# A change to a kernel

A Trainium2 kernel in Tile. Each change is traced through the code before it is run; then its result is given, and at the end why.

## The inputs

From the reference program:

~~~python
D_MODEL = 1024
BATCH = 1
SEQ = 1024
DEPTH = 1
FOX_HEADS = 8
FOX_DIM = 64
FOX_W = FOX_HEADS * FOX_DIM
DSA_HEADS = 8
DSA_DIM = 64
DSA_W = DSA_HEADS * DSA_DIM
IDX_HEADS = 8
IDX_DIM = 64
TOPK_MAX = 256
D_FF = 2816
QB = 128
ALPHA = (2.0 * DEPTH) ** 0.25
BETA = (8.0 * DEPTH) ** -0.25
LN_EPS = 1e-5
NEG_INF = -1e30
IDX_SCALE = (IDX_HEADS ** -0.5) * (IDX_DIM ** -0.5)
IN_WIDTHS = (FOX_W, FOX_W, FOX_W, FOX_HEADS,
             DSA_W, DSA_W, DSA_W, IDX_HEADS * IDX_DIM, IDX_DIM, IDX_HEADS,
             D_MODEL, D_MODEL)
IN_SCALES = (1.0, 1.0, BETA, 1.0,
             1.0, 1.0, BETA, 1.0, 1.0, 1.0,
             1.0, 1.0)
N_IN = sum(IN_WIDTHS)
kernel_name = "fox_dsa_gated_hybrid_deepnorm"
_drawn_inputs = setup_inputs
def setup_inputs(seed: int = 0) -> dict:
    key = jax.random.key(seed)
    keys = jax.random.split(key, 32)
    f32 = jnp.float32
    def nrm(k, shape, fan_in, scale=1.0):
        return jax.random.normal(k, shape, f32) * (scale * fan_in ** -0.5)
    x = jax.random.normal(keys[0], (BATCH, SEQ, D_MODEL), f32)
    in_keys = jax.random.split(keys[1], len(IN_WIDTHS))
    w_in = jnp.concatenate(
        [nrm(kk, (DEPTH, D_MODEL, w), D_MODEL, s)
         for kk, w, s in zip(in_keys, IN_WIDTHS, IN_SCALES)], axis=-1)
    b_forget = jax.random.uniform(keys[2], (DEPTH, FOX_HEADS), f32, 1.0, 6.0)
    w_branch_a = nrm(keys[3], (DEPTH, FOX_W, D_MODEL), FOX_W)
    w_branch_b = nrm(keys[4], (DEPTH, DSA_W, D_MODEL), DSA_W)
    w_out = nrm(keys[5], (DEPTH, D_MODEL, D_MODEL), D_MODEL, BETA)
    ln1_g = 1.0 + 0.02 * jax.random.normal(keys[6], (DEPTH, D_MODEL), f32)
    ln1_b = 0.02 * jax.random.normal(keys[7], (DEPTH, D_MODEL), f32)
    w_ffn_in = nrm(keys[8], (DEPTH, D_MODEL, 2 * D_FF), D_MODEL, BETA)
    w_ffn_out = nrm(keys[9], (DEPTH, D_FF, D_MODEL), D_FF, BETA)
    ln2_g = 1.0 + 0.02 * jax.random.normal(keys[10], (DEPTH, D_MODEL), f32)
    ln2_b = 0.02 * jax.random.normal(keys[11], (DEPTH, D_MODEL), f32)
    return {"x": x, "w_in": w_in, "b_forget": b_forget,
            "w_branch_a": w_branch_a, "w_branch_b": w_branch_b, "w_out": w_out,
            "ln1_g": ln1_g, "ln1_b": ln1_b,
            "w_ffn_in": w_ffn_in, "w_ffn_out": w_ffn_out,
            "ln2_g": ln2_g, "ln2_b": ln2_b}
def setup_inputs(seed=0):
    import zlib
    import numpy as np
    out = dict(_drawn_inputs(seed))
    spreads = {}
    factors = {'ln1_g': 2.732, 'ln1_b': 2.854, 'ln2_g': 2.926, 'ln2_b': 2.83}
    for name, (base, spread) in spreads.items():
        noise = np.random.default_rng([zlib.crc32(name.encode()), seed]).standard_normal(out[name].shape)
        drawn = base * np.exp(spread * noise) if base else spread * noise
        out[name] = __import__('jax').numpy.asarray(drawn.astype(out[name].dtype))
    for name, factor in factors.items():
        out[name] = (out[name] * factor).astype(out[name].dtype)
    return out
~~~

## The kernel

This version passes the check below.

~~~python
from contextlib import ExitStack
import concourse.bass as bass
import concourse.tile as tile
from concourse import mybir
from concourse._compat import with_exitstack
F32 = mybir.dt.float32
F32R = mybir.dt.float32r
BF = mybir.dt.bfloat16
I32 = mybir.dt.int32
AF = mybir.ActivationFunctionType
OP = mybir.AluOpType
AX = mybir.AxisListType
PS = bass.MemoryType.PSUM
DR = bass.MemoryType.DRAM
L = 1024
D = 1024
KT = 8
H = 8
NB = 8
FC = 22
ALPHA = 2.0 ** 0.25
LN_EPS = 1e-5
NEG = -1e30
SENT = -3e38
IDX_SCALE = (8 ** -0.5) * (64 ** -0.5)
C_FQ, C_FK, C_DQ, C_DK, C_IQ, C_GA, C_GB, C_MISC = 0, 4, 8, 12, 16, 20, 28, 36
@with_exitstack
def trunk_kernel(ctx: ExitStack, tc: tile.TileContext, xT, xn, wt, wv, wbr, wout, wfi, wfo,
                 lnp, bf, alq, alk, out):
    nc = tc.nc
    te, dve, act, pool, sp = nc.tensor, nc.vector, nc.scalar, nc.gpsimd, nc.sync
    def open_pool(name, bufs=1, **kw):
        s = ExitStack()
        p = s.enter_context(tc.tile_pool(name=name, bufs=bufs, reuse_waits="tile", **kw))
        return p, s
    cst, _c = open_pool("cst")
    ctx.enter_context(_c)
    dram, _d = open_pool("dram", space=DR)
    ctx.enter_context(_d)
    xm, _x = open_pool("xm")
    ctx.enter_context(_x)
    wp, _w = open_pool("wp")
    ctx.enter_context(_w)
    def f(ap):
        return ap.bitcast(F32)
    jp = wp.tile([128, 128], I32, name="jp", tag="wraw", bufs=2)
    pool.iota(jp, pattern=[[1, 128]], base=0, channel_multiplier=-1)
    identf = cst.tile([128, 128], F32, name="identf")
    dve.tensor_scalar(identf, jp, 0.0, None, op0=OP.is_equal)
    identb = cst.tile([128, 128], BF, name="identb")
    dve.tensor_copy(identb, identf)
    cmask = cst.tile([128, 128], BF, name="cmask")
    dve.tensor_scalar(cmask, jp, 0.0, NEG, op0=OP.is_gt, op1=OP.mult)
    sgn = cst.tile([128, 6, 8], F32, name="sgn")
    wab = cst.tile([128, 6, 8], F32, name="wab")
    epsb = cst.tile([128, 1], F32, name="epsb")
    dve.memset(epsb, LN_EPS)
    def load_w(src, hi=None, lo=None):
        raw = wp.tile([128, 1024], F32, name="wraw", tag="wraw", bufs=2)
        sp.dma_start(raw, src)
        if hi is None:
            hi = wp.tile([128, 1024], F32R, name="whi", tag="whi", bufs=2)
            lo = wp.tile([128, 1024], F32R, name="wlo", tag="wlo", bufs=2)
        act.activation(hi, raw, AF.Copy)
        pool.tensor_tensor(lo, raw, f(hi), op=OP.subtract)
        return hi, lo
    def mm3(ps, terms):
        n = len(terms)
        for i, (ah, al, bh, bl) in enumerate(terms):
            te.matmul(ps, ah, bh, start=(i == 0), stop=False)
            te.matmul(ps, al, bh, start=False, stop=False)
            te.matmul(ps, ah, bl, start=False, stop=(i == n - 1))
    XH = [xm.tile([128, KT, 512], F32R, name=f"xh{h}", tag="x", bufs=4) for h in range(2)]
    XL = [xm.tile([128, KT, 512], F32R, name=f"xl{h}", tag="x", bufs=4) for h in range(2)]
    def proj_half(ps, w, half, m=128, c0=0, n=512):
        hi, lo = w
        mm3(ps, [(hi[:, k * 128:k * 128 + m], lo[:, k * 128:k * 128 + m],
                  XH[half][:, k, c0:c0 + n], XL[half][:, k, c0:c0 + n]) for k in range(KT)])
    psA, _psA = open_pool("psA", space=PS)
    def ps_mm():
        return psA.tile([128, 512], F32, name="mm", tag="mm", bufs=1)
    def ps_s():
        return psA.tile([128, 2, 512], F32, name="S", tag="S", bufs=2)
    vdr = [dram.tile([H, 128, NB, 128], F32, name=f"vdr{b}") for b in range(2)]
    odr = [dram.tile([4, 128, L], F32, name=f"odr{b}") for b in range(2)]
    gdr = [dram.tile([8, 128, L], F32, name=f"gdr{b}") for b in range(2)]
    mdr = dram.tile([8, 128, L], F32, name="mdr")
    fbd = dram.tile([H, 8, L], F32, name="fbd")
    ald = dram.tile([H, 2, L], F32, name="ald")
    alkd = dram.tile([2, L], F32, name="alkd")
    mk, _mk = open_pool("mk")
    SM = {i: mk.tile([128, 128 * (i + 1)], F32, name=f"sm{i}") for i in range(2, 8)}
    stk, _stk = open_pool("stk")
    idx, _idx = open_pool("idx")
    rawm = wp.tile([128, 1024], F32, name="wraw", tag="wraw", bufs=2)
    sp.dma_start(rawm, wt[C_MISC])
    for k in range(KT):
        xr = idx.tile([128, L], F32, name="xr", tag="t4", bufs=4)
        sp.dma_start(xr, xT[k])
        for h in range(2):
            s = slice(h * 512, h * 512 + 512)
            act.activation(XH[h][:, k, :], xr[:, s], AF.Copy)
            dve.tensor_tensor(XL[h][:, k, :], xr[:, s], f(XH[h][:, k, :]), op=OP.subtract)
        if k == 0:
            whm = wp.tile([128, 1024], F32R, name="whi", tag="whi", bufs=2)
            wlm = wp.tile([128, 1024], F32R, name="wlo", tag="wlo", bufs=2)
            act.activation(whm, rawm, AF.Copy)
            pool.tensor_tensor(wlm, rawm, f(whm), op=OP.subtract)
    ik1 = idx.tile([128, L], F32R, name="ik1")
    ik2 = idx.tile([128, L], F32R, name="ik2")
    iwT = idx.tile([8, L], F32, name="iwT")
    bft = cst.tile([128, 1], F32, name="bft")
    sp.dma_start(bft[32:40], bf)
    z = idx.tile([128, L], F32, name="z", tag="t4", bufs=4)
    for h in range(2):
        s = slice(h * 512, h * 512 + 512)
        ps = ps_mm()
        proj_half(ps, (whm, wlm), h)
        act.activation(ik1[64:128, s], ps[64:128], AF.Copy)
        dve.tensor_tensor(ik2[64:128, s], ps[64:128], f(ik1[64:128, s]), op=OP.subtract)
        act.activation(iwT[0:8, s], ps[0:8], AF.Copy, scale=IDX_SCALE)
        dve.tensor_scalar(z[32:40, s], ps[32:40], bft[32:40], None, op0=OP.add)
    sp.dma_start(f(ik1[0:64]), f(ik1[64:128]))
    sp.dma_start(f(ik2[0:64]), f(ik2[64:128]))
    pw = psA.tile([128, 6, 8], F32, name="pw", tag="T", bufs=2)
    for b in range(6):
        te.transpose(pw[:, b, :], iwT[0:8, (b + 2) * 128:(b + 3) * 128], identf[0:8, 0:8])
    act.activation(wab, pw, AF.Abs)
    act.activation(sgn, pw, AF.Sign)
    R = slice(32, 40)
    def t4(name):
        return idx.tile([128, L], F32, name=name, tag="t4", bufs=4)
    e = t4("e")
    act.activation(e[R], z[R], AF.Abs)
    act.activation(e[R], e[R], AF.Exp, scale=-1.0)
    u = t4("u")
    dve.tensor_scalar(u[R], e[R], 1.0, None, op0=OP.add)
    ln = t4("ln")
    act.activation(ln[R], u[R], AF.Ln)
    dve.scalar_tensor_tensor(e[R], u[R], 1.0, e[R], op0=OP.subtract, op1=OP.subtract)
    act.activation(u[R], ln[R], AF.Exp, scale=-1.0)
    dve.tensor_tensor(e[R], e[R], u[R], op=OP.mult)
    dve.tensor_tensor(ln[R], ln[R], e[R], op=OP.subtract)
    dve.scalar_tensor_tensor(z[R], z[R], 0.0, ln[R], op0=OP.min, op1=OP.subtract)
    one = idx.tile([128, 128], F32, name="one")
    dve.memset(one, 1.0)
    cs = e
    for b in range(NB):
        s = slice(b * 128, b * 128 + 128)
        dve.tensor_tensor_scan(cs[R, s], one[R], z[R, s], 0.0, op0=OP.mult, op1=OP.add)
    tot = cst.tile([128, NB], F32, name="tot")
    off = cst.tile([128, NB], F32, name="off")
    dve.tensor_copy(tot[R], cs[R].rearrange("p (b t) -> p b t", b=NB)[:, :, 127])
    dve.tensor_tensor_scan(off[R], one[R, :NB], tot[R], 0.0, op0=OP.mult, op1=OP.add)
    dve.tensor_tensor(off[R], off[R], tot[R], op=OP.subtract)
    dve.tensor_tensor(cs[R].rearrange("p (b t) -> p b t", b=NB),
                      cs[R].rearrange("p (b t) -> p b t", b=NB),
                      off[R][:, :, None].to_broadcast([8, NB, 128]), op=OP.add)
    rr = [idx.tile([128, L], F32R, name=f"rr{i}", tag="t4", bufs=4) for i in range(2)]
    act.activation(rr[0][R], cs[R], AF.Copy)
    dve.tensor_tensor(rr[1][R], cs[R], f(rr[0][R]), op=OP.subtract)
    sp.dma_start(fbd[:, 0, :], f(rr[0][R]))
    sp.dma_start(fbd[:, 1, :], f(rr[1][R]))
    r2 = [idx.tile([128, L], F32R, name=f"r2{i}", tag="t4", bufs=4) for i in range(2)]
    for i in range(2):
        act.activation(r2[i][R], f(rr[i][R]), AF.Copy, scale=-1.0)
        sp.dma_start(fbd[:, 6 + i, :], f(r2[i][R]))
    on = idx.tile([128, L], F32R, name="on", tag="t4", bufs=4)
    act.activation(on[R], cs[R], AF.Copy, scale=0.0, bias=1.0)
    for r in (2, 3, 4, 5):
        sp.dma_start(fbd[:, r, :], f(on[R]))
    ar = idx.tile([128, L], F32, name="ar", tag="t4", bufs=4)
    sp.dma_start(ar[0:16], alq)
    sp.dma_start(ar[32:34], alk)
    arr = idx.tile([128, L], F32R, name="arr", tag="t4", bufs=4)
    act.activation(arr[0:16], ar[0:16], AF.Copy)
    act.activation(arr[32:34], ar[32:34], AF.Copy)
    sp.dma_start(ald.rearrange("h r t -> (h r) t"), f(arr[0:16]))
    sp.dma_start(alkd, f(arr[32:34]))
    for c in range(4):
        w = load_w(wt[C_IQ + c])
        iq = [idx.tile([128, 768], F32R, name="iq", tag="iq", bufs=4) for _ in range(2)]
        for q, (half, c0, n, d0) in enumerate(((0, 256, 256, 0), (1, 0, 512, 256))):
            ps = ps_mm()
            proj_half(ps[:, :n], w, half, c0=c0, n=n)
            for a in range(2):
                src = ps[a * 64:a * 64 + 64, :n]
                t = iq[a][:, d0:d0 + n]
                act.activation(t[0:64], src, AF.Copy)
                dve.tensor_tensor(t[64:128], src, f(t[0:64]), op=OP.subtract)
        for a in range(2):
            h = 2 * c + a
            for i in range(2, 8):
                n = 128 * (i + 1)
                nch = 1 if n <= 512 else 2
                m = n // nch
                S = ps_s()
                lq = iq[a][:, (i - 2) * 128:(i - 1) * 128]
                for x in range(nch):
                    te.matmul(S[:, x, :m], lq, ik1[:, x * m:x * m + m], start=True, stop=False)
                    te.matmul(S[:, x, :m], lq, ik2[:, x * m:x * m + m], start=False, stop=True)
                r = idx.tile([128, L], F32, name="r", tag="r", bufs=3)
                rv = r[:, :n].rearrange("p (a b) -> p a b", a=nch)
                act.activation(rv, S[:, :nch, :m], AF.Relu, scale=wab[:, i - 2, h:h + 1])
                if h == 0:
                    dve.tensor_scalar(SM[i], r[:, :n], sgn[:, i - 2, h:h + 1], None, op0=OP.mult)
                else:
                    dve.scalar_tensor_tensor(SM[i], r[:, :n], sgn[:, i - 2, h:h + 1], SM[i],
                                             op0=OP.mult, op1=OP.add)
    for i in range(2, 8):
        dg = SM[i][:, i * 128:]
        pool.affine_select(dg, dg, pattern=[[-1, 128]], base=0, channel_multiplier=1,
                           compare_op=OP.is_ge, fill=NEG)
    _idx.close()
    def topk(i):
        for _ in range(32):
            m8 = mk.tile([128, 8], F32, name="m8", tag="m8", bufs=2)
            dve.max(m8, SM[i])
            dve.match_replace(SM[i], m8, SM[i], SENT)
        dve.tensor_scalar(SM[i], SM[i], SENT, NEG, op0=OP.not_equal, op1=OP.mult)
    def v_proj(br):
        vw, _vw = open_pool("vw")
        for g in range(2):
            raw = vw.tile([128, KT, 256], F32, name="vraw", tag="vraw", bufs=1)
            sp.dma_start(raw, wv[br * 2 + g])
            vh = vw.tile([128, KT, 256], F32R, name="vh", tag="vh", bufs=1)
            vl = vw.tile([128, KT, 256], F32R, name="vl", tag="vl", bufs=1)
            for k in range(0, KT, 4):
                act.activation(vh[:, k:k + 4], raw[:, k:k + 4], AF.Copy)
                pool.tensor_tensor(vl[:, k:k + 4], raw[:, k:k + 4], f(vh[:, k:k + 4]), op=OP.subtract)
            for t in range(NB):
                half, c0 = divmod(t * 128, 512)
                ps = ps_mm()[:, :256]
                mm3(ps, [(XH[half][:, k, c0:c0 + 128], XL[half][:, k, c0:c0 + 128], vh[:, k], vl[:, k])
                         for k in range(KT)])
                st = vw.tile([128, 4, 128], F32R, name="vst", tag="vst", bufs=3)
                pv = ps.rearrange("p (h d) -> p h d", h=4)
                act.activation(st[:, :, 0:64], pv, AF.Copy)
                dve.tensor_tensor(st[:, :, 64:128], pv, f(st[:, :, 0:64]), op=OP.subtract)
                sp.dma_start(vdr[br][g * 4:g * 4 + 4, :, t, :].rearrange("h p c -> p h c"), f(st))
        _vw.close()
    def gate(br, c, at):
        w = load_w(wt[(C_GA, C_GB)[br] + c])
        g = at.tile([128, L], F32, name="g", tag="og", bufs=3)
        for h in range(2):
            ps = ps_mm()
            proj_half(ps, w, h)
            act.activation(g[:, h * 512:h * 512 + 512], ps, AF.Tanh, scale=0.5)
        sp.dma_start(gdr[br][c], g)
    def head(br, at, a, Q1, K1, Q2, K2, nb, V, o):
        for G in range(4):
            P = []
            for i in (2 * G, 2 * G + 1):
                n = 128 * (i + 1)
                nn = max(n, 256)
                nch = 1 if n <= 512 else 2
                m = nn // nch
                S = ps_s()
                qs = slice(i * 128, i * 128 + 128)
                diag = br == 0 or i < 2
                d0 = i * 128 - (nch - 1) * m
                for x in range(nch):
                    ks = slice(x * m, x * m + m)
                    te.matmul(S[:, x, :m], Q1[:, qs], K1[:, ks], start=True, stop=False)
                    if diag and x == nch - 1:
                        te.matmul(S[:, x, d0:d0 + 128], identb, cmask, start=False, stop=False)
                    te.matmul(S[:, x, :m], Q2[:64 + nb, qs], K2[:64 + nb, ks], start=False, stop=True)
                m = n // nch
                Sv = S[:, :nch, :m]
                p = at.tile([128, L], F32, name="p", tag="p", bufs=4)[:, :n]
                pv = p.rearrange("p (a b) -> p a b", a=nch)
                st = at.tile([128, 4], F32, name="st", tag="st", bufs=6)
                if diag:
                    dve.tensor_reduce(st[:, 1:2], Sv, axis=AX.XY, op=OP.max, negate=True)
                    act.activation(pv, Sv, AF.Exp, bias=st[:, 1:2], accum_out=st[:, 2:3])
                else:
                    dve.tensor_tensor_reduce(pv, Sv, SM[i].rearrange("p (a b) -> p a b", a=nch), 1.0, SENT,
                                             op0=OP.add, op1=OP.max, accum_out=st[:, 0:1])
                    dve.tensor_scalar(st[:, 1:2], st[:, 0:1], -1.0, None, op0=OP.mult)
                    act.activation(p, p, AF.Exp, bias=st[:, 1:2], accum_out=st[:, 2:3])
                dve.reciprocal(st[:, 3:4], st[:, 2:3])
                pool.tensor_scalar(p, p, st[:, 3:4], 1.0, op0=OP.mult, op1=OP.mult)
                P.append(p)
            O = psA.tile([128, 256], F32, name="O", tag="O", bufs=1)
            for y in range(G + 1):
                T = psA.tile([128, 512], F32, name="T", tag="T", bufs=2)
                ph = at.tile([128, 512], F32R, name="ph", tag="ph", bufs=4)
                pl = at.tile([128, 512], F32R, name="pl", tag="pl", bufs=4)
                last = y == G
                blocks = [(1, 0, 0), (2, 0, 1), (3, 1, 1)] if last else \
                    [(0, 0, 0), (1, 0, 1), (2, 1, 0), (3, 1, 1)]
                if last:
                    blocks = [(2, 0, 0), (3, 0, 1), (1, 1, 1)]
                    c = 128
                    pool.memset(f(ph[:, 0:128]), 0.0)
                    pool.memset(f(pl[:, 0:128]), 0.0)
                else:
                    c = 0
                for s, jj, qq in blocks:
                    j = 2 * y + jj
                    te.transpose(T[:, s * 128:s * 128 + 128], P[qq][:, j * 128:j * 128 + 128], identf)
                act.activation(ph[:, c:], T[:, c:], AF.Copy)
                dve.tensor_tensor(pl[:, c:], T[:, c:], f(ph[:, c:]), op=OP.subtract)
                for jj in range(2):
                    j = 2 * y + jj
                    r0 = ((1 - jj) if last else jj) * 256
                    te.matmul(O, V[:, j, :], ph[:, r0:r0 + 256], start=(j == 0), stop=False)
                    te.matmul(O, V[:, j, :], pl[:, r0:r0 + 256], start=False, stop=(last and jj == 1))
            tmp = at.tile([64, 256], F32, name="tmp", tag="tmp", bufs=1)
            act.activation(tmp, O[64:128], AF.Copy)
            dve.tensor_tensor(o[a * 64:a * 64 + 64, G * 256:G * 256 + 256], O[0:64], tmp, op=OP.add)
    def attention(br):
        at, _at = open_pool(f"at{br}")
        qc, kc = ((C_FQ, C_FK), (C_DQ, C_DK))[br]
        nb = 4 if br == 0 else 2
        for pr in range(4):
            wq = load_w(wt[qc + pr])
            wk = load_w(wt[kc + pr])
            T = []
            for a in range(2):
                T.append([stk.tile([128, L], F32R, name=nm, tag=nm, bufs=3) for nm in ("Q1", "K1", "Q2", "K2")])
            for h in range(2):
                s = slice(h * 512, h * 512 + 512)
                ps = ps_mm()
                proj_half(ps, wq, h)
                for a in range(2):
                    Q1 = T[a][0]
                    src = ps[a * 64:a * 64 + 64]
                    act.activation(Q1[0:64, s], src, AF.Copy, scale=0.125)
                    dve.scalar_tensor_tensor(Q1[64:128, s], src, 0.125, f(Q1[0:64, s]),
                                             op0=OP.mult, op1=OP.subtract)
            for h in range(2):
                s = slice(h * 512, h * 512 + 512)
                ps = ps_mm()
                proj_half(ps, wk, h)
                for a in range(2):
                    K1, K2 = T[a][1], T[a][3]
                    src = ps[a * 64:a * 64 + 64]
                    act.activation(K1[0:64, s], src, AF.Copy)
                    dve.tensor_tensor(K2[0:64, s], src, f(K1[0:64, s]), op=OP.subtract)
            o = at.tile([128, L], F32, name="o", tag="og", bufs=3)
            for a in range(2):
                hd = 2 * pr + a
                Q1, K1, Q2, K2 = T[a]
                sp.dma_start(f(Q2[0:64]), f(Q1[0:64]))
                sp.dma_start(f(K1[64:128]), f(K1[0:64]))
                if br == 0:
                    sp.dma_start(f(Q2[64:68]), fbd[hd, 0:4])
                    sp.dma_start(f(K2[64:68]), fbd[hd, 4:8])
                else:
                    sp.dma_start(f(Q2[64:66]), ald[hd])
                    sp.dma_start(f(K2[64:66]), alkd)
                V = at.tile([128, NB, 128], F32R, name="V", tag="V", bufs=2)
                sp.dma_start(f(V), vdr[br][hd])
                head(br, at, a, Q1, K1, Q2, K2, nb, V, o)
            sp.dma_start(odr[br][pr], o)
            for c in (2 * pr, 2 * pr + 1):
                gate(br, c, at)
        _at.close()
    def branch(br, psum, emit):
        bp, _bp = open_pool(f"bp{br}")
        oh, ol = [], []
        for k in range(4):
            raw = bp.tile([128, L], F32, name="oraw", tag="oraw", bufs=2)
            sp.dma_start(raw, odr[br][k])
            oh.append(bp.tile([128, L], F32R, name=f"oh{k}"))
            ol.append(bp.tile([128, L], F32R, name=f"ol{k}"))
            act.activation(oh[k], raw, AF.Copy)
            dve.tensor_tensor(ol[k], raw, f(oh[k]), op=OP.subtract)
        for c in range(8):
            if c % 2 == 0:
                wh, wl = load_w(wbr[br, c // 2])
            g = bp.tile([128, L], F32, name="g", tag="g", bufs=2)
            sp.dma_start(g, gdr[br][c])
            ps = psum()
            for h in range(2):
                s = slice(h * 512, h * 512 + 512)
                b0 = (c % 2) * 512
                mm3(ps[:, h, :], [(wh[:, b0 + k * 128:b0 + k * 128 + 128], wl[:, b0 + k * 128:b0 + k * 128 + 128],
                                   oh[k][:, s], ol[k][:, s]) for k in range(4)])
            dve.scalar_tensor_tensor(g.rearrange("p (a b) -> p a b", a=2), g.rearrange("p (a b) -> p a b", a=2),
                                     1.0, ps, op0=OP.add, op1=OP.mult)
            emit(c, g, bp)
        _bp.close()
    v_proj(0)
    attention(0)
    for i in range(2, 8):
        topk(i)
    branch(0, ps_s, lambda c, g, bp: sp.dma_start(mdr[c], g))
    v_proj(1)
    attention(1)
    _stk.close()
    _mk.close()
    wo, _wo = open_pool("wo")
    WOH, WOL = [], []
    for k in range(KT):
        WOH.append(wo.tile([128, D], F32R, name=f"woh{k}"))
        WOL.append(wo.tile([128, D], F32R, name=f"wol{k}"))
    MH = [xm.tile([128, KT, 512], F32R, name=f"mh{h}", tag="x", bufs=4) for h in range(2)]
    ML = [xm.tile([128, KT, 512], F32R, name=f"ml{h}", tag="x", bufs=4) for h in range(2)]
    def emit_b(c, g, bp):
        m = bp.tile([128, L], F32, name="m", tag="m", bufs=1)
        sp.dma_start(m, mdr[c])
        pool.tensor_tensor(g, g, m, op=OP.add)
        for h in range(2):
            s = slice(h * 512, h * 512 + 512)
            act.activation(MH[h][:, c], g[:, s], AF.Copy, scale=0.5)
            dve.scalar_tensor_tensor(ML[h][:, c], g[:, s], 0.5, f(MH[h][:, c]), op0=OP.mult, op1=OP.subtract)
    branch(1, ps_s, emit_b)
    for k in range(KT):
        load_w(wout[k * 128:k * 128 + 128], WOH[k], WOL[k])
    _psA.close()
    fin, _fin = open_pool("fin", side="right")
    ctx.enter_context(_fin)
    Y = [fin.tile([128, D], F32, name=f"y{t}") for t in range(NB)]
    for t in range(NB):
        sp.dma_start(Y[t], xn[t * 128:t * 128 + 128])
    def ln_vec(i):
        v = fin.tile([128, D], F32, name=f"ln{i}", tag=f"ln{i % 2}")
        sp.dma_start(v, lnp[i:i + 1].to_broadcast([128, D]))
        return v
    def layer_norm(y, g, b):
        bs = fin.tile([128, 2, 6], F32, name="bs", tag="bs", bufs=2)
        for h in range(2):
            dve.bn_stats(bs[:, h, :], y[:, h * 512:h * 512 + 512])
        mv = fin.tile([128, 6], F32, name="mv", tag="mv", bufs=2)
        dve.bn_aggr(mv[:, 0:2], bs)
        act.activation(mv[:, 2:3], mv[:, 1:2], AF.Sqrt, bias=epsb)
        dve.reciprocal(mv[:, 3:4], mv[:, 2:3])
        dve.tensor_scalar(mv[:, 4:5], mv[:, 1:2], LN_EPS, mv[:, 3:4], op0=OP.add, op1=OP.mult)
        dve.scalar_tensor_tensor(mv[:, 5:6], mv[:, 4:5], -0.5, mv[:, 3:4], op0=OP.mult, op1=OP.mult)
        dve.scalar_tensor_tensor(mv[:, 4:5], mv[:, 5:6], 1.5, mv[:, 3:4], op0=OP.add, op1=OP.mult)
        dve.tensor_scalar(y, y, mv[:, 0:1], mv[:, 4:5], op0=OP.subtract, op1=OP.mult)
        dve.tensor_tensor(y, y, g, op=OP.mult)
        pool.tensor_tensor(y, y, b, op=OP.add)
    psB, _psB = open_pool("psB", space=PS)
    g1, b1 = ln_vec(0), ln_vec(1)
    X1H, X1L = [], []
    for half in range(2):
        X1H.append(xm.tile([128, KT, 512], F32R, name=f"x1h{half}", tag="x", bufs=4))
        X1L.append(xm.tile([128, KT, 512], F32R, name=f"x1l{half}", tag="x", bufs=4))
        for t in range(half * 4, half * 4 + 4):
            c0 = t * 128 - half * 512
            ps = psB.tile([128, 2, 512], F32, name="ob", tag="ob", bufs=2)
            for n in range(2):
                ns = slice(n * 512, n * 512 + 512)
                mm3(ps[:, n, :], [(MH[half][:, k, c0:c0 + 128], ML[half][:, k, c0:c0 + 128],
                                   WOH[k][:, ns], WOL[k][:, ns]) for k in range(KT)])
            yv = Y[t].rearrange("p (a b) -> p a b", a=2)
            dve.scalar_tensor_tensor(yv, yv, ALPHA, ps, op0=OP.mult, op1=OP.add)
            layer_norm(Y[t], g1, b1)
        for t in range(half * 4, half * 4 + 4):
            c0 = t * 128 - half * 512
            for q in range(2):
                tp = psB.tile([128, 4, 128], F32, name="tp", tag="tp", bufs=2)
                for k in range(4):
                    te.transpose(tp[:, k, :], Y[t][:, (q * 4 + k) * 128:(q * 4 + k) * 128 + 128], identf)
                hv = X1H[half][:, q * 4:q * 4 + 4, c0:c0 + 128]
                act.activation(hv, tp, AF.Copy)
                dve.tensor_tensor(X1L[half][:, q * 4:q * 4 + 4, c0:c0 + 128], tp, f(hv), op=OP.subtract)
            pool.tensor_scalar(Y[t], Y[t], ALPHA, 1.0, op0=OP.mult, op1=OP.mult)
    _wo.close()
    _psB.close()
    ff, _ff = open_pool("ff")
    psC, _psC = open_pool("psC", space=PS)
    XH[:] = X1H
    XL[:] = X1L
    GRP = 2
    g2, b2 = ln_vec(2), ln_vec(3)
    def ffn_in(c):
        wg = load_w(wfi[c])
        wu = load_w(wfi[FC + c])
        hh = ff.tile([128, L], F32R, name="hh", tag="hh", bufs=GRP + 2)
        hl = ff.tile([128, L], F32R, name="hl", tag="hl", bufs=GRP + 2)
        for h in range(2):
            s = slice(h * 512, h * 512 + 512)
            pg = psC.tile([128, 512], F32, name="pg", tag="pg", bufs=2)
            proj_half(pg, wg, h)
            pu = psC.tile([128, 512], F32, name="pu", tag="pu", bufs=2)
            proj_half(pu, wu, h)
            sg = ff.tile([128, 512], F32, name="sg", tag="sg", bufs=3)
            act.activation(sg, pg, AF.Silu)
            dve.tensor_tensor(sg, pu, sg, op=OP.mult)
            act.activation(hh[:, s], sg, AF.Copy)
            pool.tensor_tensor(hl[:, s], sg, f(hh[:, s]), op=OP.subtract)
        oh = ff.tile([128, D], F32R, name="foh", tag="foh", bufs=GRP + 1)
        ol = ff.tile([128, D], F32R, name="fol", tag="fol", bufs=GRP + 1)
        load_w(wfo[c * 128:c * 128 + 128], oh, ol)
        return hh, hl, oh, ol
    def ffn_out(hs, last):
        for t in range(NB):
            ts = slice(t * 128, t * 128 + 128)
            ps = psC.tile([128, 2, 512], F32, name="po", tag="po", bufs=2)
            for n in range(2):
                ns = slice(n * 512, n * 512 + 512)
                mm3(ps[:, n, :], [(hh[:, ts], hl[:, ts], oh[:, ns], ol[:, ns]) for hh, hl, oh, ol in hs])
            yv = Y[t].rearrange("p (a b) -> p a b", a=2)
            dve.tensor_tensor(yv, ps, yv, op=OP.add)
            if last:
                layer_norm(Y[t], g2, b2)
                sp.dma_start(out[t * 128:t * 128 + 128], Y[t])
    prev = None
    for gr in range(FC // GRP):
        hs = [ffn_in(gr * GRP + i) for i in range(GRP)]
        if prev is not None:
            ffn_out(prev, False)
        prev = hs
    ffn_out(prev, True)
    _psC.close()
    _ff.close()
def _layout(i):
    import numpy as np
    def chunks(w):
        k, n = w.shape
        return w.reshape(k // 128, 128, n // 128, 128).transpose(2, 1, 0, 3)
    x = np.asarray(i["x"])[0]
    w = np.asarray(i["w_in"])[0]
    misc = np.zeros((1024, 128), w.dtype)
    misc[:, 0:8] = w[:, 3656:3664]
    misc[:, 32:40] = w[:, 1536:1544]
    misc[:, 64:128] = w[:, 3592:3656]
    tr = np.concatenate([w[:, 0:1024], w[:, 1544:2568], w[:, 3080:3592], w[:, 3664:5712], misc], axis=1)
    wt = chunks(tr).reshape(-1, 128, 1024)
    v = np.concatenate([w[:, 1024:1536], w[:, 2568:3080]], axis=1)
    wv = v.reshape(8, 128, 4, 256).transpose(2, 1, 0, 3)
    wbr = np.stack([chunks(np.asarray(i[n])[0]) for n in ("w_branch_a", "w_branch_b")])
    wbr = wbr.reshape(2, 4, 2, 128, 512).transpose(0, 1, 3, 2, 4).reshape(2, 4, 128, 1024)
    wfi = chunks(np.asarray(i["w_ffn_in"])[0]).reshape(-1, 128, 1024)
    lnp = np.stack([np.asarray(i[n])[0] for n in ("ln1_g", "ln1_b", "ln2_g", "ln2_b")])
    t = np.arange(1024, dtype=np.float32)
    alq = np.zeros((16, 1024), np.float32)
    for h in range(8):
        alq[2 * h] = -(2.0 ** -(h + 1)) * t
        alq[2 * h + 1] = 2.0 ** -(h + 1)
    alk = np.stack([np.ones(1024, np.float32), t])
    return {"xT": x.T, "xn": x, "wt": wt, "wv": wv, "wbr": wbr, "wout": np.asarray(i["w_out"])[0],
            "wfi": wfi, "wfo": np.asarray(i["w_ffn_out"])[0], "lnp": lnp,
            "bf": np.asarray(i["b_forget"]).reshape(8, 1), "alq": alq, "alk": alk}
def kernel(**inputs):
    import numpy as _np
    import concourse.bacc as _bacc
    import concourse.tile as _tile
    from concourse import mybir as _mybir
    from concourse.bass_utils import run_bass_kernel_spmd as _run
    nc = _bacc.Bacc("TRN2", target_bir_lowering=False, num_devices=1)
    arrays, args = {}, {}
    for name, a in _layout(inputs).items():
        a = _np.ascontiguousarray(a)
        arrays[f"in_{name}_dram"] = a
        args[name] = nc.dram_tensor(f"in_{name}_dram", a.shape, _mybir.dt.from_np(a.dtype),
                                    kind="ExternalInput").ap()
    args["xT"] = args["xT"].rearrange("(k p) t -> k p t", p=128)
    o = nc.dram_tensor("out_0_dram", (1024, 1024), _mybir.dt.float32, kind="ExternalOutput").ap()
    with _tile.TileContext(nc) as tc:
        trunk_kernel(tc, **args, out=o)
    r = _run(nc, [arrays], core_ids=[0])
    return r.results[0]["out_0_dram"].reshape(1, 1024, 1024)
~~~

## The check

Each version is built for the chip and then run in the instruction-level simulator with its race detector on. The run must end, and the outputs must be finite and agree with the reference within bounds. A version can fail by a data race, a semaphore race, a deadlock, NaN or inf, wrong values, a read of memory that it has not written, or a refusal by the build. The simulator fills memory that was never written with NaN and refuses most reads of bytes that still belong to an earlier tile. Tile gives a tile its slot at its first write; tiles of one tag take their slots in the order in which the code first writes them, while other ready work may be reordered; a deadlock over slots is found when the kernel is built.

## Change 1, to the kernel above

~~~diff
--- before.py
+++ after.py
@@ -23,9 +23,10 @@
 NEG = -1e30
 SENT = -3e38
 IDX_SCALE = (8 ** -0.5) * (64 ** -0.5)
-C_FQ, C_FK, C_DQ, C_DK, C_IQ, C_GA, C_GB, C_MISC = 0, 4, 8, 12, 16, 20, 28, 36
+NMM, NT = 1, 2
+C_FQ, C_FK, C_FV, C_DQ, C_DK, C_DV, C_IQ, C_GA, C_GB, C_MISC = 0, 4, 8, 12, 16, 20, 24, 28, 36, 44
 @with_exitstack
-def trunk_kernel(ctx: ExitStack, tc: tile.TileContext, xT, xn, wt, wv, wbr, wout, wfi, wfo,
+def trunk_kernel(ctx: ExitStack, tc: tile.TileContext, xT, xn, wt, wbr, wout, wfi, wfo,
                  lnp, bf, alq, alk, out):
     nc = tc.nc
     te, dve, act, pool, sp = nc.tensor, nc.vector, nc.scalar, nc.gpsimd, nc.sync
@@ -78,10 +79,9 @@
                   XH[half][:, k, c0:c0 + n], XL[half][:, k, c0:c0 + n]) for k in range(KT)])
     psA, _psA = open_pool("psA", space=PS)
     def ps_mm():
-        return psA.tile([128, 512], F32, name="mm", tag="mm", bufs=1)
+        return psA.tile([128, 512], F32, name="mm", tag="mm", bufs=NMM)
     def ps_s():
         return psA.tile([128, 2, 512], F32, name="S", tag="S", bufs=2)
-    vdr = [dram.tile([H, 128, NB, 128], F32, name=f"vdr{b}") for b in range(2)]
     odr = [dram.tile([4, 128, L], F32, name=f"odr{b}") for b in range(2)]
     gdr = [dram.tile([8, 128, L], F32, name=f"gdr{b}") for b in range(2)]
     mdr = dram.tile([8, 128, L], F32, name="mdr")
@@ -122,7 +122,7 @@
         dve.tensor_scalar(z[32:40, s], ps[32:40], bft[32:40], None, op0=OP.add)
     sp.dma_start(f(ik1[0:64]), f(ik1[64:128]))
     sp.dma_start(f(ik2[0:64]), f(ik2[64:128]))
-    pw = psA.tile([128, 6, 8], F32, name="pw", tag="T", bufs=2)
+    pw = psA.tile([128, 6, 8], F32, name="pw", tag="T", bufs=NT)
     for b in range(6):
         te.transpose(pw[:, b, :], iwT[0:8, (b + 2) * 128:(b + 3) * 128], identf[0:8, 0:8])
     act.activation(wab, pw, AF.Abs)
@@ -218,36 +218,69 @@
             dve.max(m8, SM[i])
             dve.match_replace(SM[i], m8, SM[i], SENT)
         dve.tensor_scalar(SM[i], SM[i], SENT, NEG, op0=OP.not_equal, op1=OP.mult)
-    def v_proj(br):
-        vw, _vw = open_pool("vw")
-        for g in range(2):
-            raw = vw.tile([128, KT, 256], F32, name="vraw", tag="vraw", bufs=1)
-            sp.dma_start(raw, wv[br * 2 + g])
-            vh = vw.tile([128, KT, 256], F32R, name="vh", tag="vh", bufs=1)
-            vl = vw.tile([128, KT, 256], F32R, name="vl", tag="vl", bufs=1)
-            for k in range(0, KT, 4):
-                act.activation(vh[:, k:k + 4], raw[:, k:k + 4], AF.Copy)
-                pool.tensor_tensor(vl[:, k:k + 4], raw[:, k:k + 4], f(vh[:, k:k + 4]), op=OP.subtract)
-            for t in range(NB):
-                half, c0 = divmod(t * 128, 512)
-                ps = ps_mm()[:, :256]
-                mm3(ps, [(XH[half][:, k, c0:c0 + 128], XL[half][:, k, c0:c0 + 128], vh[:, k], vl[:, k])
-                         for k in range(KT)])
-                st = vw.tile([128, 4, 128], F32R, name="vst", tag="vst", bufs=3)
-                pv = ps.rearrange("p (h d) -> p h d", h=4)
-                act.activation(st[:, :, 0:64], pv, AF.Copy)
-                dve.tensor_tensor(st[:, :, 64:128], pv, f(st[:, :, 0:64]), op=OP.subtract)
-                sp.dma_start(vdr[br][g * 4:g * 4 + 4, :, t, :].rearrange("h p c -> p h c"), f(st))
-        _vw.close()
-    def gate(br, c, at):
+    at, _at = open_pool("at")
+    def gate(br, c):
         w = load_w(wt[(C_GA, C_GB)[br] + c])
-        g = at.tile([128, L], F32, name="g", tag="og", bufs=3)
         for h in range(2):
             ps = ps_mm()
             proj_half(ps, w, h)
-            act.activation(g[:, h * 512:h * 512 + 512], ps, AF.Tanh, scale=0.5)
-        sp.dma_start(gdr[br][c], g)
-    def head(br, at, a, Q1, K1, Q2, K2, nb, V, o):
+            g = at.tile([128, 512], F32, name="g", tag="g", bufs=3)
+            act.activation(g, ps, AF.Tanh, scale=0.5)
+            sp.dma_start(gdr[br][c, :, h * 512:h * 512 + 512], g)
+    def project(br, pr):
+        qc, kc, vc = ((C_FQ, C_FK, C_FV), (C_DQ, C_DK, C_DV))[br]
+        T = [[stk.tile([128, L], F32R, name=nm, tag=nm, bufs=3) for nm in ("Q1", "K1", "Q2", "K2")]
+             for _ in range(2)]
+        w = load_w(wt[qc + pr])
+        for h in range(2):
+            s = slice(h * 512, h * 512 + 512)
+            ps = ps_mm()
+            proj_half(ps, w, h)
+            for a in range(2):
+                Q1 = T[a][0]
+                src = ps[a * 64:a * 64 + 64]
+                act.activation(Q1[0:64, s], src, AF.Copy, scale=0.125)
+                dve.scalar_tensor_tensor(Q1[64:128, s], src, 0.125, f(Q1[0:64, s]),
+                                         op0=OP.mult, op1=OP.subtract)
+        w = load_w(wt[kc + pr])
+        for h in range(2):
+            s = slice(h * 512, h * 512 + 512)
+            ps = ps_mm()
+            proj_half(ps, w, h)
+            for a in range(2):
+                K1, K2 = T[a][1], T[a][3]
+                src = ps[a * 64:a * 64 + 64]
+                act.activation(K1[0:64, s], src, AF.Copy)
+                dve.tensor_tensor(K2[0:64, s], src, f(K1[0:64, s]), op=OP.subtract)
+        for a in range(2):
+            hd = 2 * pr + a
+            Q1, K1, Q2, K2 = T[a]
+            sp.dma_start(f(Q2[0:64]), f(Q1[0:64]))
+            sp.dma_start(f(K1[64:128]), f(K1[0:64]))
+            if br == 0:
+                sp.dma_start(f(Q2[64:68]), fbd[hd, 0:4])
+                sp.dma_start(f(K2[64:68]), fbd[hd, 4:8])
+            else:
+                sp.dma_start(f(Q2[64:66]), ald[hd])
+                sp.dma_start(f(K2[64:66]), alkd)
+        V = [at.tile([128, NB, 128], F32R, name="V", tag="V", bufs=3) for _ in range(2)]
+        w = load_w(wt[vc + pr])
+        for h in range(2):
+            ps = ps_mm()
+            proj_half(ps, w, h)
+            vT = at.tile([128, 512], F32, name="vT", tag="g", bufs=3)
+            act.activation(vT, ps, AF.Copy)
+            tv = ps_mm().rearrange("p (t c) -> p t c", t=4)
+            for t in range(4):
+                te.transpose(tv[:, t, :], vT[:, t * 128:t * 128 + 128], identf)
+            for a in range(2):
+                src = tv[:, :, a * 64:a * 64 + 64]
+                hv = V[a][:, h * 4:h * 4 + 4, 0:64]
+                act.activation(hv, src, AF.Copy)
+                dve.tensor_tensor(V[a][:, h * 4:h * 4 + 4, 64:128], src, f(hv), op=OP.subtract)
+        return [t + [v] for t, v in zip(T, V)]
+    def head(br, hd, Q1, K1, Q2, K2, V):
+        nb = 4 if br == 0 else 2
         for G in range(4):
             P = []
             for i in (2 * G, 2 * G + 1):
@@ -283,9 +316,9 @@
                 P.append(p)
             O = psA.tile([128, 256], F32, name="O", tag="O", bufs=1)
             for y in range(G + 1):
-                T = psA.tile([128, 512], F32, name="T", tag="T", bufs=2)
+                T = psA.tile([128, 512], F32, name="T", tag="T", bufs=NT)
                 ph = at.tile([128, 512], F32R, name="ph", tag="ph", bufs=4)
-                pl = at.tile([128, 512], F32R, name="pl", tag="pl", bufs=4)
+                pl = at.tile([128, 512], F32R, name="pl", tag="pl", bufs=3)
                 last = y == G
                 blocks = [(1, 0, 0), (2, 0, 1), (3, 1, 1)] if last else \
                     [(0, 0, 0), (1, 0, 1), (2, 1, 0), (3, 1, 1)]
@@ -308,55 +341,10 @@
                     te.matmul(O, V[:, j, :], pl[:, r0:r0 + 256], start=False, stop=(last and jj == 1))
             tmp = at.tile([64, 256], F32, name="tmp", tag="tmp", bufs=1)
             act.activation(tmp, O[64:128], AF.Copy)
-            dve.tensor_tensor(o[a * 64:a * 64 + 64, G * 256:G * 256 + 256], O[0:64], tmp, op=OP.add)
-    def attention(br):
-        at, _at = open_pool(f"at{br}")
-        qc, kc = ((C_FQ, C_FK), (C_DQ, C_DK))[br]
-        nb = 4 if br == 0 else 2
-        for pr in range(4):
-            wq = load_w(wt[qc + pr])
-            wk = load_w(wt[kc + pr])
-            T = []
-            for a in range(2):
-                T.append([stk.tile([128, L], F32R, name=nm, tag=nm, bufs=3) for nm in ("Q1", "K1", "Q2", "K2")])
-            for h in range(2):
-                s = slice(h * 512, h * 512 + 512)
-                ps = ps_mm()
-                proj_half(ps, wq, h)
-                for a in range(2):
-                    Q1 = T[a][0]
-                    src = ps[a * 64:a * 64 + 64]
-                    act.activation(Q1[0:64, s], src, AF.Copy, scale=0.125)
-                    dve.scalar_tensor_tensor(Q1[64:128, s], src, 0.125, f(Q1[0:64, s]),
-                                             op0=OP.mult, op1=OP.subtract)
-            for h in range(2):
-                s = slice(h * 512, h * 512 + 512)
-                ps = ps_mm()
-                proj_half(ps, wk, h)
-                for a in range(2):
-                    K1, K2 = T[a][1], T[a][3]
-                    src = ps[a * 64:a * 64 + 64]
-                    act.activation(K1[0:64, s], src, AF.Copy)
-                    dve.tensor_tensor(K2[0:64, s], src, f(K1[0:64, s]), op=OP.subtract)
-            o = at.tile([128, L], F32, name="o", tag="og", bufs=3)
-            for a in range(2):
-                hd = 2 * pr + a
-                Q1, K1, Q2, K2 = T[a]
-                sp.dma_start(f(Q2[0:64]), f(Q1[0:64]))
-                sp.dma_start(f(K1[64:128]), f(K1[0:64]))
-                if br == 0:
-                    sp.dma_start(f(Q2[64:68]), fbd[hd, 0:4])
-                    sp.dma_start(f(K2[64:68]), fbd[hd, 4:8])
-                else:
-                    sp.dma_start(f(Q2[64:66]), ald[hd])
-                    sp.dma_start(f(K2[64:66]), alkd)
-                V = at.tile([128, NB, 128], F32R, name="V", tag="V", bufs=2)
-                sp.dma_start(f(V), vdr[br][hd])
-                head(br, at, a, Q1, K1, Q2, K2, nb, V, o)
-            sp.dma_start(odr[br][pr], o)
-            for c in (2 * pr, 2 * pr + 1):
-                gate(br, c, at)
-        _at.close()
+            o = at.tile([64, 256], F32, name="o", tag="o", bufs=3)
+            dve.tensor_tensor(o, O[0:64], tmp, op=OP.add)
+            r0 = (hd % 2) * 64
+            sp.dma_start(odr[br][hd // 2, r0:r0 + 64, G * 256:G * 256 + 256], o)
     def branch(br, psum, emit):
         bp, _bp = open_pool(f"bp{br}")
         oh, ol = [], []
@@ -382,13 +370,21 @@
                                      1.0, ps, op0=OP.add, op1=OP.mult)
             emit(c, g, bp)
         _bp.close()
-    v_proj(0)
-    attention(0)
-    for i in range(2, 8):
-        topk(i)
-    branch(0, ps_s, lambda c, g, bp: sp.dma_start(mdr[c], g))
-    v_proj(1)
-    attention(1)
+    gates = [(br, c) for br in range(2) for c in range(8)]
+    ngate = (3, 3, 3, 3, 1, 1, 1, 1)
+    unit = [project(0, 0)]
+    for n in range(8):
+        br, pr = divmod(n, 4)
+        if n < 7:
+            unit.append(project(*divmod(n + 1, 4)))
+        if n == 4:
+            for i in range(2, 8):
+                topk(i)
+        for a in range(2):
+            head(br, 2 * pr + a, *unit[n][a])
+        for _ in range(ngate[n]):
+            gate(*gates.pop(0))
+    _at.close()
     _stk.close()
     _mk.close()
     wo, _wo = open_pool("wo")
@@ -406,6 +402,7 @@
             s = slice(h * 512, h * 512 + 512)
             act.activation(MH[h][:, c], g[:, s], AF.Copy, scale=0.5)
             dve.scalar_tensor_tensor(ML[h][:, c], g[:, s], 0.5, f(MH[h][:, c]), op0=OP.mult, op1=OP.subtract)
+    branch(0, ps_s, lambda c, g, bp: sp.dma_start(mdr[c], g))
     branch(1, ps_s, emit_b)
     for k in range(KT):
         load_w(wout[k * 128:k * 128 + 128], WOH[k], WOL[k])
@@ -519,10 +516,8 @@
     misc[:, 0:8] = w[:, 3656:3664]
     misc[:, 32:40] = w[:, 1536:1544]
     misc[:, 64:128] = w[:, 3592:3656]
-    tr = np.concatenate([w[:, 0:1024], w[:, 1544:2568], w[:, 3080:3592], w[:, 3664:5712], misc], axis=1)
+    tr = np.concatenate([w[:, 0:1536], w[:, 1544:3080], w[:, 3080:3592], w[:, 3664:5712], misc], axis=1)
     wt = chunks(tr).reshape(-1, 128, 1024)
-    v = np.concatenate([w[:, 1024:1536], w[:, 2568:3080]], axis=1)
-    wv = v.reshape(8, 128, 4, 256).transpose(2, 1, 0, 3)
     wbr = np.stack([chunks(np.asarray(i[n])[0]) for n in ("w_branch_a", "w_branch_b")])
     wbr = wbr.reshape(2, 4, 2, 128, 512).transpose(0, 1, 3, 2, 4).reshape(2, 4, 128, 1024)
     wfi = chunks(np.asarray(i["w_ffn_in"])[0]).reshape(-1, 128, 1024)
@@ -533,7 +528,7 @@
         alq[2 * h] = -(2.0 ** -(h + 1)) * t
         alq[2 * h + 1] = 2.0 ** -(h + 1)
     alk = np.stack([np.ones(1024, np.float32), t])
-    return {"xT": x.T, "xn": x, "wt": wt, "wv": wv, "wbr": wbr, "wout": np.asarray(i["w_out"])[0],
+    return {"xT": x.T, "xn": x, "wt": wt, "wbr": wbr, "wout": np.asarray(i["w_out"])[0],
             "wfi": wfi, "wfo": np.asarray(i["w_ffn_out"])[0], "lnp": lnp,
             "bf": np.asarray(i["b_forget"]).reshape(8, 1), "alq": alq, "alk": alk}
 def kernel(**inputs):
~~~

### Trace

1. The diff, in order:
 - Constants: `NMM, NT = 1, 2`, and new chunk numbers `C_FV`, `C_DV`, up to `C_MISC = 44`. `wv` leaves the signature.
 - `ps_mm` uses `bufs=NMM`, `pw` uses `bufs=NT`, and `vdr` is gone.
 - `v_proj` is removed. A single pool `at` opens after `_idx.close()`.
 - `gate` uses [128,512] tiles of tag `g`, with a DMA per half.
 - `project` makes Q1, K1, Q2, K2 and V. V comes by projection, copy to `vT`, four transposes, and a split into high and low parts.
 - `head` takes `hd`. `T` uses `bufs=NT`, `pl` goes from 4 to 3 buffers, and `o` becomes [64,256] with a DMA per G.
 - The driver loop projects unit n+1 before the heads of unit n. Top-k sits at n == 4, and the gates are spread out.
 - `branch(0)` moves to after `wo` opens.
 - `_layout` has new columns in `tr` and no `wv`.

2. Chunk numbering. The input widths put fox q, k, v in 0:1536, forget in 1536:1544, DSA q, k, v in 1544:3080, index q in 3080:3592, index k in 3592:3656, index weights in 3656:3664 and gates in 3664:5712. The new `tr` gives 12 + 12 + 4 + 16 + 1 = 45 chunks. The starts are FQ 0, FK 4, FV 8, DQ 12, DK 16, DV 20, IQ 24, GA 28, GB 36 and MISC 44, which match the constants one by one. `args` is built from the returned keys, and both it and the signature lack `wv`.

3. PSUM. `mm` takes 1 bank, `S` takes 2 × 2, `T` takes 2 (with `pw` sharing that tag) and `O` takes 1. The sum is 8 banks, the whole memory, as in the version before.

4. SBUF at the attention peak is near the limit, so in bytes. xm 65536, wp 24576, mk 16896 + 64, stk 4 × 3 × 4096 = 49152. For `at`: g 6144, V 12288, p 16384, st 192, ph 8192, pl 6144, tmp 1024, o 3072, in all 53440. Constants come to about 1536. The total is 211200, under about 208 KiB. The old `at` pool was og 12288 + V 8192 + p 16384 + st 192 + ph 8192 + pl 8192 + tmp 1024 = 54464, so this stage shrinks by 1024 bytes whatever the padding of `st`.

5. Pool order. The open stack is mk, stk, idx; idx closes and `at` takes its place. Later `_at`, `_stk` and `_mk` close in reverse order. The name bp0 is opened over wo: 64 + 64 + 24 + about 48 KiB, less than bp1's load at the same place, since bp0 has no `m`.

6. Does projecting ahead block on slots? Unit 0 takes two of the three slots in each of Q1, K1, Q2, K2. `project(0,1)` gives its a = 0 tiles the third slot. The a = 1 write `act.activation(Q1[0:64, s], ...)` needs the slot of unit 0's head 0, whose readers are traced later. While it is blocked, the project holds `mm`, both whi/wlo pairs (Q and K weights) and a wraw.
 The pending head 0 writes tags S, p, st, O, T, ph, pl, tmp and o. None of these is used in `project`, and head 0 already has its five operands. It is therefore ready work that may be reordered ahead. When it ends, Q1, K1, Q2, K2 and V each free a slot and the project goes on.

7. A middle trip, n = 3: `project(1,0)` likewise gets one free slot plus the slot of head (3,0). `fbd` is read only for br 0, `ald` and `alkd` only for br 1. Gates of trip n need `mm`, wraw, whi and `g` after the project, but no head needs a gate, so there is no circle. At n = 7 nothing is projected, and only heads and one gate remain.

8. V has three slots. V[0] of unit n+1 takes the third and V[1] waits for head (n,0). The blocked write `act.activation(hv, src, AF.Copy)` for a = 1 holds `tv` in the only `mm` slot. Head (n,0) needs no `mm`, so the wait ends. Could `ps` and `tv` wait on each other with one bank? `tv` is first written by a transpose that reads `vT`, and `ps` is last read by the copy into `vT`. The copy frees the bank first, so one slot suffices.

9. The V arithmetic. `proj_half` with a weight chunk gives [128 channels, 512 tokens]. `te.transpose(tv[:, t, :], vT[:, t * 128:...], identf)` gives tokens on partitions and channels on columns, in fp32 into one 2 KiB bank. Half h fills blocks h*4 to h*4+3, so j = 0..7 are all written. Columns 0:64 hold the high part and 64:128 the low part, the order `O[0:64]` + `O[64:128]` expects. Channels a*64 onward are head 2*pr + a. Does a later transpose's flag damage the earlier ones in the bank? The Trainium skill's PSUM page says clearing touches bits and not data, and that packed transposes are fine because nothing accumulates.

10. Operands. The VectorE subtraction reads one PSUM tensor and one SBUF tensor, within the limit of one PSUM tensor input. GpSimd is given no PSUM. V is now written by engines as F32R, like K1 and Q1.

11. Uninitialised rows. For br 0, Q2 and K2 rows 0:68 are written and `[:64 + nb]` with nb = 4 reads exactly those. For br 1 it is 66 and 66. Q1's rows 64:128 come from VectorE and K1's by DMA.

12. Output paths. Per head, four DMAs cover `odr[br][hd // 2, r0:r0 + 64, ...]` with r0 = 0 or 64; two heads fill 128 rows and G = 0..3 fills 1024 columns. `gate` writes both halves of `gdr[br][c]`. The counts 3·4 + 1·4 = 16 consume the list exactly. Could `branch` read these before they land? They are DRAM tiles, so the read after write is tracked; queue order is not relied upon.

13. Top-k. It is traced at n == 4 before any `head(1, ...)`. SM is read only where `diag` is false, in br 1 with i ≥ 2, so every mask read follows `topk(i)`. Before n = 4 no head reads SM.

14. Moved `branch(0)`. It takes `ps_s` and load slots, and reads `odr` and `gdr` after all units. MH and ML share tag `x` with XH and XL, but are first written in `emit_b`, after the last gate has read XH. `mdr[c]` is written by branch 0 before branch 1 reads it.

15. Weighing. No step leads to a failure. The riskiest new access is the write of unit n+1's a = 1 tiles, which waits on readers traced later. It is closed by `head` using only tags that `project` never holds. The remaining doubt is how the builder's scheduler treats such a backwards slot wait, and after that small numerical shifts. The forecast is a pass.

Verdict before the run: it passes the check (chance of passing: 87 in 100).

### Result

The version passed the check.

## Why change 1 passed

A near version deadlocked:

~~~text
DeadlockException: Deadlock detected!
Tile whi_1301 (needed by I-1303, InstActivation from kernel.py::64) is waiting for a slot of tag 'whi' (without tag= or offset=, a tile's tag is its name) of pool 'wp' (bufs=2); all of that tag's slots are held by whi_1163, whi_1227.
Tile wraw_1931 (needed by I-1932, InstDMACopy from kernel.py::60) is waiting for a slot of tag 'wraw' (without tag= or offset=, a tile's tag is its name) of pool 'wp' (bufs=2); all of that tag's slots are held by wraw_1299, wraw_1869.
[cut]
~~~

From that version to this one:

~~~diff
--- before.py
+++ after.py
@@ -24,4 +24,5 @@
 SENT = -3e38
 IDX_SCALE = (8 ** -0.5) * (64 ** -0.5)
+NMM, NT = 1, 2
 C_FQ, C_FK, C_FV, C_DQ, C_DK, C_DV, C_IQ, C_GA, C_GB, C_MISC = 0, 4, 8, 12, 16, 20, 24, 28, 36, 44
 @with_exitstack
@@ -79,5 +80,5 @@
     psA, _psA = open_pool("psA", space=PS)
     def ps_mm():
-        return psA.tile([128, 512], F32, name="mm", tag="mm", bufs=1)
+        return psA.tile([128, 512], F32, name="mm", tag="mm", bufs=NMM)
     def ps_s():
         return psA.tile([128, 2, 512], F32, name="S", tag="S", bufs=2)
@@ -122,5 +123,5 @@
     sp.dma_start(f(ik1[0:64]), f(ik1[64:128]))
     sp.dma_start(f(ik2[0:64]), f(ik2[64:128]))
-    pw = psA.tile([128, 6, 8], F32, name="pw", tag="T", bufs=2)
+    pw = psA.tile([128, 6, 8], F32, name="pw", tag="T", bufs=NT)
     for b in range(6):
         te.transpose(pw[:, b, :], iwT[0:8, (b + 2) * 128:(b + 3) * 128], identf[0:8, 0:8])
@@ -270,5 +271,5 @@
             vT = at.tile([128, 512], F32, name="vT", tag="g", bufs=3)
             act.activation(vT, ps, AF.Copy)
-            tv = psA.tile([128, 4, 128], F32, name="tv", tag="T", bufs=2)
+            tv = ps_mm().rearrange("p (t c) -> p t c", t=4)
             for t in range(4):
                 te.transpose(tv[:, t, :], vT[:, t * 128:t * 128 + 128], identf)
@@ -316,5 +317,5 @@
             O = psA.tile([128, 256], F32, name="O", tag="O", bufs=1)
             for y in range(G + 1):
-                T = psA.tile([128, 512], F32, name="T", tag="T", bufs=2)
+                T = psA.tile([128, 512], F32, name="T", tag="T", bufs=NT)
                 ph = at.tile([128, 512], F32R, name="ph", tag="ph", bufs=4)
                 pl = at.tile([128, 512], F32R, name="pl", tag="pl", bufs=3)
~~~

The easiest break is the backward slot wait. `project` for unit n+1 runs ahead of the heads of unit n, and its second Q1 tile needs a fourth slot (`bufs=3`, two held by unit n and one by its own first Q1 tile). That slot is freed only by head (n,0), which stands later in the code. The head must therefore be able to run in the middle of the project.

The line that allows it is `tv = ps_mm().rearrange(...)`. Tag `mm` is not used by `head`, and `project` and `head` now share no tag.

The near version wrote `tv` under tag `T`. Tiles of one tag are first written in code order, so the head's `T` had to follow `tv`. `tv` had to follow the V projection, behind the blocked Q1 write, and that write waited for the head: a cycle. The only other edits set `NMM` and `NT` to the same values, 1 and 2.

The printed message names only `whi` and `wraw`. The waiting `whi_1301`, with the held `wraw_1299`, is likely the V weight load queued behind the Q and K weights of the stalled project, and the waiting `wraw_1931` is a later load; tag `T` is not in the uncut part. The rule on first-write order comes from the stated behaviour of Tile, not from the message.

On a chip. No chip run of this version is shown, and a pass in the simulator leaves that open.

The trace in hindsight. Step 6 decided it: it lists the head's tags and finds none of them used in `project`. Step 8 closes the single `mm` slot shared by `ps` and `tv`. The recount agrees: 8 PSUM banks, 53440 and 54464 bytes for the two `at` pools, 211200 in total, and 16 gates. Step 6 uses disjoint tags without spelling out the first-write order that makes them matter. The pass settles step 15's doubt about the backward slot wait and small numerical shifts, in the build and simulator.

To carry over. When a projection is issued ahead of the consumers that free its slots, list every tag that both sides use. A shared tag, even with free slots, makes the consumer's first write wait for the blocked producer's.
